# A change to a kernel

A Trainium2 kernel in Tile for eight cores. Each change is traced through the code before it is run; then its result is given, and at the end why.

## The inputs

From the reference program:

~~~python
D_MODEL = 1024
BATCH = 1
SEQ = 2048
DEPTH = 2
CHUNK = 64
HEAD_DIM = 64
RMS_EPS = 1e-6
ATTN_SCALE = HEAD_DIM ** -0.5
A_HEADS = 4
A_V_DIM = 2 * HEAD_DIM
A_QK = A_HEADS * 2 * HEAD_DIM
A_WIDTH = A_HEADS * A_V_DIM
A_Q_BLOCK = 128
B_HEADS = 8
B_KV_HEADS = 2
B_GROUP = B_HEADS // B_KV_HEADS
B_WIDTH = B_HEADS * HEAD_DIM
B_KV = B_KV_HEADS * HEAD_DIM
WINDOW = 128
WINDOW_CHUNKS = WINDOW // CHUNK
T5_BUCKETS = 32
T5_MAX_DIST = 128
C_HEADS = 16
C_WIDTH = C_HEADS * HEAD_DIM
C_LEFT_CHUNKS = 8
C_BAND = (C_LEFT_CHUNKS + 1) * CHUNK
C_REL_CLIP = 128
EVEN_SIZES = (A_QK, A_QK, A_WIDTH, A_WIDTH, B_WIDTH, B_KV, B_KV, B_WIDTH)
EVEN_IN = 2 * A_QK + 2 * A_WIDTH + 2 * B_WIDTH + 2 * B_KV
EVEN_OUT = A_WIDTH + B_WIDTH
ODD_IN = 4 * C_WIDTH
N_EVEN = (DEPTH + 1) // 2
N_ODD = DEPTH // 2
kernel_name = 'chunk_causal_hybrid_diffattn_swa_chunkattn'
_drawn_inputs = setup_float32
def setup_float32(seed: int = 0) -> dict:
    key = jax.random.key(0)
    ks = jax.random.split(key, 12)
    def nrm(k, shape, scale):
        return jax.random.normal(k, shape, jnp.float32) * scale
    return {
        'x': nrm(ks[0], (BATCH, SEQ, D_MODEL), 1.0),
        'norm_g': 1.0 + nrm(ks[1], (DEPTH, D_MODEL), 0.02),
        'final_g': 1.0 + nrm(ks[2], (D_MODEL,), 0.02),
        't5_table': nrm(ks[3], (T5_BUCKETS, A_HEADS + B_HEADS), 0.2),
        'w_in_even': nrm(ks[4], (N_EVEN, D_MODEL, EVEN_IN), D_MODEL ** -0.5),
        'w_out_even': nrm(ks[5], (N_EVEN, EVEN_OUT, D_MODEL), EVEN_OUT ** -0.5),
        'lam_params': nrm(ks[6], (N_EVEN, 4, HEAD_DIM), 0.1),
        'subln_g': 1.0 + nrm(ks[7], (N_EVEN, A_V_DIM), 0.02),
        'sinks': nrm(ks[8], (N_EVEN, B_HEADS), 0.5),
        'w_in_odd': nrm(ks[9], (N_ODD, D_MODEL, ODD_IN), D_MODEL ** -0.5),
        'w_out_odd': nrm(ks[10], (N_ODD, C_WIDTH, D_MODEL), C_WIDTH ** -0.5),
        'c_rel_bias': nrm(ks[11], (N_ODD, C_HEADS, 2 * C_REL_CLIP + 1), 0.2),
    }
def setup_float32(seed=0):
    import zlib
    import numpy as np
    out = dict(_drawn_inputs(seed))
    spreads = {}
    factors = {'norm_g': 4.019, 'final_g': 7.758, 'subln_g': 8.0, 'sinks': 64.0, 'c_rel_bias': 7.612}
    for name, (base, spread) in spreads.items():
        noise = np.random.default_rng([zlib.crc32(name.encode()), seed]).standard_normal(out[name].shape)
        drawn = base * np.exp(spread * noise) if base else spread * noise
        out[name] = jnp.asarray(drawn.astype(out[name].dtype))
    for name, factor in factors.items():
        out[name] = (out[name] * factor).astype(out[name].dtype)
    return out
def setup_inputs():
    return {k: jnp.asarray(v).astype(jnp.bfloat16) for k, v in setup_float32(0).items()}
~~~

## The kernel

This version passes the check below. Parts that the changes do not touch are left out, as marked.

~~~python
import math
from contextlib import ExitStack
import numpy as np
import concourse.bass as bass
from concourse import mybir
from concourse.libnrt import ArmIdentity
from concourse.kernels.custom_comms.operand import get_peer_info
F16, BF, F32 = mybir.dt.float16, mybir.dt.bfloat16, mybir.dt.float32
AF, OP, AX, ET = mybir.ActivationFunctionType, mybir.AluOpType, mybir.AxisListType, mybir.EngineType
G = [list(range(8))]
NEG = -60000.0
EPS = 1e-6
# ... lines 13 to 33 left out
def kernel(tc, ins, outs):
# ... lines 35 to 39 left out
    PSUM = bass.MemoryType.PSUM
    V, S, T, P = nc.vector, nc.scalar, nc.tensor, nc.gpsimd
# ... lines 42 to 63 left out
    c_id = nc.inline_tensor(np.stack([np.eye(128), np.eye(128)[::-1]], 1).astype(f16), name="idn")
# ... lines 65 to 68 left out
    gat = [nc.dram_tensor(f"gat{b}", [8, 128, 1024], BF) for b in range(2)]
    def toep(d, h, w, n):
        full = d[:, :]
        return bass.AP(tensor=full.tensor, offset=0, ap=[[1, 128], [w, h], [1, n]])
    with (
        tc.tile_pool(name="po", bufs=2, space=PSUM) as po,
        tc.tile_pool(name="cst", bufs=1) as cst,
        tc.tile_pool(name="reg", bufs=1) as reg,
        tc.tile_pool(name="wk", bufs=2) as wk,
    ):
        ps = {}
        def psum_narrow():
# ... lines 81 to 83 left out
            ps["one"] = ps["stack"].enter_context(tc.tile_pool(name="pn", bufs=6, space=PSUM, reuse_waits="tile"))
        def psum_wide():
            ps["stack"].close()
            ps["stack"] = ExitStack()
            ps["two"] = ps["stack"].enter_context(tc.tile_pool(name="pw", bufs=2, space=PSUM, reuse_waits="tile"))
            ps["one"] = ps["stack"].enter_context(tc.tile_pool(name="pn", bufs=2, space=PSUM, reuse_waits="tile"))
        def bank(shape, dt=F32):
            return ps["two"].tile(shape, dt, name="bank", tag="bank")
        def one(shape, dt=F32):
            return ps["one"].tile(shape, dt, name="one", tag="one")
        def rev(ap):
            return bass.AP(tensor=ap.tensor, offset=ap.offset + 127, ap=[*ap.ap[:-1], [-1, 128]])
        psum_narrow()
        def small(shape, dt=F32):
            return po.tile(shape, dt, name="sm", tag="o")
        def bc(ap, n=128):
            return ap.broadcast_to([128, n])
        ij = cst.tile([128, 2, 128], F16, name="ij")
        idn, J = ij[:, 0, :], ij[:, 1, :]
        wrm = cst.tile([128, 512], F16, name="wrm")
        P.memset(wrm[:], 0.0)
        mhalf = cst.tile([128, 4], F32, name="mhalf")
        P.memset(mhalf[:], -0.5)
        warm = cst.tile([128, 4], F32, name="warm")
        S.activation(out=warm[:], in_=mhalf[:], func=AF.Exp)
# ... lines 109 to 114 left out
        def check_rows(ls, n, vt, np_, name):
# ... lines 116 to 128 left out
            fl = wk.tile([1, 1], mybir.dt.int32, name=name, tag="ckf")
            V.tensor_copy(out=fl[:], in_=pf[:])
            return fl
        def ok_of(fl):
            return nc.values_load(fl[0:1, 0:1], engines=[ET.PE, ET.Activation, ET.DVE, ET.Pool, ET.SP], min_val=0, max_val=128)
        def shift_of(rm, n, name):
            pc = small([128, 16])
            T.matmul(pc[:, 0:n], lhsT=ones[:], rhs=rm, start=True, stop=True)
            c = cst.tile([128, 1], F32, name=name)
            V.tensor_reduce(out=c[:], in_=pc[:, 0:n], axis=AX.X, op=OP.add)
            V.tensor_scalar(out=c[:], in0=c[:], scalar1=-1.0 / (128 * n), scalar2=None, op0=OP.mult)
            return c
        wo = cst.tile([128, 8, 1024], BF, name="wo")
        xres = cst.tile([128, 2, 1024], BF, name="xres")
# ... lines 143 to 145 left out
        wi = {s: reg.tile([128, 8, 1024], BF, name=f"wi{s}", offset=16384 * o) for s, o in ((1, 0), (2, 1))}
        def rstd_of(ss, n, scale, name):
            t = wk.tile([128, 4], F32, name=name + "t", tag="rst")
            r = wk.tile([128, 4], F32, name=name + "r", tag="rsr", bufs=3)
            P.tensor_scalar(out=t[:, :n], in0=ss, scalar1=scale, scalar2=EPS, op0=OP.mult, op1=OP.add)
            P.tensor_tensor(out=r[:, :n], in0=t[:, :n], in1=mhalf[:, :n], op=OP.pow)
            return r
        with tc.tile_pool(name="l0", bufs=1) as l0:
# ... lines 154 to 156 left out
            xh = reg.tile([128, 1024], BF, name="xh", offset=73728)
            xns = [reg.tile([128, 1024], F16, name=f"xn{i}", offset=75776 + 2048 * i) for i in range(4)]
            wB = l0.tile([128, 8, 1280], BF, name="wB")
            hTB = l0.tile([128, 8, 384], F16, name="hTB")
# ... lines 161 to 201 left out
            nc.scalar.dma_start(out=t5h[:], in_=ins["t5_table"][:, bass.ds(hd, 1)])
            nc.scalar.dma_start(out=ohAt[:], in_=c_ohA[bass.ds(par, 1), :, :].rearrange("o a b -> (o a) b"))
# ... lines 204 to 210 left out
            nc.sync.dma_start(out=xres[:], in_=ins["x"][0, bass.ds(pid * 256, 256), :].rearrange("(t p) d -> p t d", p=128))
            nc.sync.dma_start(out=xh[:], in_=ins["x"][0, bass.ds(((pid + 7) % 8) * 256 + 128, 128), :])
            nc.sync.dma_start(out=mkAt[:], in_=c_mkA[bass.ds(par, 1), :, :].rearrange("o a b -> (o a) b"))
# ... lines 214 to 216 left out
            nc.sync.dma_start(out=kB[64:66, :, :], in_=c_mkB[bass.ds(pid, 1)].rearrange("o r k n -> (o r) k n"))
            for i in range(0, 2080, 512):
                n = min(512, 2080 - i)
                nc.sync.dma_start(out=zv[:, i:i + n], in_=wrm[:, 0:n])
            nc.sync.dma_start(out=wB[:], in_=w0[:, 2048:3328].rearrange("(t p) c -> p t c", p=128))
            P.memset(vA[:, :, :, 128:130], 1.0)
            P.memset(kB[0:64, :, 320:384], 0.0)
            P.memset(vB[:, :, :, 64:65], 2.0)
# ... lines 225 to 231 stand in the diff
            g0 = l0.tile([128, 8], F32, name="g0")
            V.tensor_copy(out=g0[:], in_=pgm[:])
            psA = small([1, 512])
            T.matmul(psA[:], lhsT=t5h[:], rhs=ohAt[:], start=True, stop=True)
            farA = l0.tile([1, 1], F32, name="farA")
            V.tensor_copy(out=farA[:], in_=psA[:, 0:1])
            V.tensor_scalar(out=vtA[:], in0=psA[:], scalar1=farA[:], scalar2=None, op0=OP.subtract)
            nc.sync.dma_start(out=dA[:, :], in_=vtA[:])
            psB = small([8, 320])
# ... lines 241 to 251 left out
            V.tensor_tensor(out=BA[:], in0=BAr[:], in1=mkAt[:], op=OP.add)
            nc.sync.dma_start(out=BB[:, :, 0:192], in_=toep(dB, 8, 320, 192))
            P.memset(BB[:, :, 192:256], NEG)
            P.memset(BB[64:128, :, 128:192], NEG)
            P.memset(BB[0:64, :, 0:64], NEG)
            xcnt = [0]
            def norm_tiles(srcs, dve=()):
                xl = []
                n = len(srcs)
                ss = wk.tile([128, 4], F32, name="ss", bufs=3)
                for i in range(n):
                    if i in dve:
                        V.tensor_tensor_reduce(out=xns[(xcnt[0] + i) % 4][:], in0=srcs[i], in1=srcs[i], scale=1.0, scalar=0.0, op0=OP.mult, op1=OP.add, accum_out=ss[:, i:i + 1])
                    else:
                        S.activation(out=xns[(xcnt[0] + i) % 4][:], in_=srcs[i], func=AF.Square, accum_out=ss[:, i:i + 1])
                rs = rstd_of(ss[:, 0:n], n, 1.0 / 1024, "rx")
                for i in range(n):
                    t = xns[xcnt[0] % 4]
                    xcnt[0] += 1
                    V.tensor_scalar(out=t[:], in0=srcs[i], scalar1=rs[:, i:i + 1], scalar2=None, op0=OP.mult)
                    xl.append(t)
                return xl
            def transp(xl, dst, lo):
                n = len(xl) * 128
                per = 4 if n <= 256 else 2
                for dp in range(8 // per):
                    pt = one([128, per, n], F16)
                    for k in range(per):
                        for t, xn in enumerate(xl):
                            d = dp * per + k
                            T.transpose(pt[:, k, t * 128:(t + 1) * 128], xn[:, d * 128:(d + 1) * 128], idn)
                    for k in range(per):
                        d = dp * per + k
                        if dp % 2:
                            S.activation(out=dst(d), in_=pt[:, k, lo:n], func=AF.Copy, scale=g0[:, d:d + 1])
                        else:
                            V.tensor_scalar(out=dst(d), in0=pt[:, k, lo:n], scalar1=g0[:, d:d + 1], scalar2=None, op0=OP.mult)
            def projA(c):
# ... lines 290 to 297 left out
                S.copy(out=kA[:, bass.ds(par, 1), 2 * c:2 * c + 2, :].rearrange("p o j k -> p (o j k)"), in_=pk[:])
                V.tensor_copy(out=vA[:, bass.ds(par, 1), 2 * c:2 * c + 2, 0:128].rearrange("p o j k -> p (o j) k"), in_=pv[:])
                if c < 2:
                    V.tensor_copy(out=kS[:, cs], in_=pk[:])
            xp = norm_tiles([xa[:, i, :] for i in (0, 1)], (1,))
            for c in range(4):
                transp(xp, lambda d: hT[:, d, c * 256:(c + 1) * 256], 0)
                if c < 3:
                    xp = norm_tiles([xa[:, 2 * c + 2 + i, :] for i in range(2)])
                projA(c)
            with tc.collective(replica_groups=G, shared_outs=[kA[:], vA[:]], sems=1, stream="kv") as cc:
                for arm in tc.SwitchCoreId([ET.Pool], n=128):
                    r = arm.logical % 8
                    pr = r % 2
                    cc.remote_dma(kA[:, pr], kA[:, pr], remote_sem=cc.sems[0], **route(arm, r, r ^ 1, False))
                    cc.remote_dma(vA[:, pr], vA[:, pr], remote_sem=cc.sems[0], **route(arm, r, r ^ 1, True))
                cc.wait_inc(cc.sems[0], 16, acquire=[kA[:], vA[:]])
            sub = l0.tile([128, 128], F32, name="sub")
            V.tensor_scalar(out=sub[:], in0=sgl[:], scalar1=0.4, scalar2=None, op0=OP.mult)
            lpp = l0.tile([128, 2, 64], F32, name="lpp")
            V.tensor_tensor(out=lpp[:], in0=lpt[:, :, 0, :], in1=lpt[:, :, 1, :], op=OP.mult)
            lps = l0.tile([128, 2], F32, name="lps")
            V.tensor_reduce(out=lps[:], in_=lpp[:], axis=AX.X, op=OP.add)
            lpe = l0.tile([128, 2], F32, name="lpe")
# ... lines 322 to 327 stand in the diff
                for d in range(8):
                    T.matmul(pq[:], lhsT=wA[:, d, 0, :], rhs=hT[:, d, cs], start=(d == 0), stop=(d == 7))
                V.tensor_scalar(out=qA[:, cs], in0=pq[:], scalar1=0.125, scalar2=None, op0=OP.mult)
            def a_gate(c):
                pg = one([128, 4, 128])
                for t in range(4):
                    j = c * 4 + t
                    for d in range(8):
                        T.matmul(pg[:, t, :], lhsT=hT[:, d, j * 128:(j + 1) * 128], rhs=wA[:, d, 3, :], start=(d == 0), stop=(d == 7))
                th = wk.tile([128, 4, 128], F32, name="th", tag="th", bufs=1)
                S.activation(out=th[:], in_=pg[:], func=AF.Tanh, scale=0.5)
                V.scalar_tensor_tensor(out=th[:], in0=th[:], scalar=1.0, in1=pg[:], op0=OP.add, op1=OP.mult)
                P.tensor_tensor(out=gA[:, c * 4:(c + 1) * 4, :], in0=th[:], in1=sub[:].unsqueeze(1).broadcast_to([128, 4, 128]), op=OP.mult)
            with tc.manual_schedule(engines={ET.PE}):
# ... lines 342 to 344 left out
                for m in range(2):
                    sm = one([128, 512])
                    T.matmul(sm[:], lhsT=qA[m * 64:m * 64 + 64, 0:128], rhs=kS[m * 64:m * 64 + 64, :], start=True, stop=True)
                    V.tensor_reduce(out=rmA[:, m:m + 1], in_=sm[:], axis=AX.X, op=OP.max)
                a_gate(0)
                ncA = shift_of(rmA[:], 2, "ncA")
                a_gate(1)
            S.activation(out=EBA[:], in_=rev(BA[:].rearrange("p (a q) -> p a q", a=3)), func=AF.Exp)
# ... lines 353 to 360 stand in the diff
            for tl in (wo, wi[1], wi[2]):
                P.tensor_copy(out=tl[:, 0, 0:1], in_=vA[:, 0, 0, 0:1])
            nc.sync.dma_start(out=wo[:], in_=ins["w_out_even"][0].rearrange("(t p) c -> p t c", p=128))
            ld_w1(1)
            ld_w1(2)
            wi[0] = reg.tile([128, 8, 1024], BF, name="wi0", offset=32768)
            wi[3] = reg.tile([128, 8, 1024], BF, name="wi3", offset=49152)
            wo1 = reg.tile([128, 8, 1024], BF, name="wo1", offset=65536)
            ld_w1(0)
            ld_w1(3)
            nc.sync.dma_start(out=wo1[:], in_=ins["w_out_odd"][0].rearrange("(t p) c -> p t c", p=128))
            def b_q(ct):
                pq = one([128, 256])
                for d in range(8):
                    T.matmul(pq[:], lhsT=wB[:, d, ct * 128:(ct + 1) * 128], rhs=hTB[:, d, 64:320], start=(d == 0), stop=(d == 7))
                for e in range(2):
# ... lines 377 to 379 left out
                    if ct % 2 == 0:
                        V.tensor_scalar(out=dst, in0=src, scalar1=0.125, scalar2=None, op0=OP.mult)
                    else:
                        S.mul(out=dst, in_=src, mul=0.125)
            def b_k():
                pk = one([128, 320])
# ... lines 386 to 397 left out
            def b_g(b):
                pg = one([128, 512])
                for d in range(8):
                    T.matmul(pg[:], lhsT=hTB[:, d, 64 + b * 128:192 + b * 128], rhs=wB[:, d, 768:1280], start=(d == 0), stop=(d == 7))
                th = wk.tile([128, 512], F32, name="thB", tag="th", bufs=1)
# ... lines 403 to 405 left out
            def b_sample():
                for kv in range(2):
                    sp = one([128, 2, 256])
# ... lines 409 to 419 left out
            def b_st(u):
                b, kv = units[u]
                st = bank([128, 2, 4, 128])
# ... lines 423 to 425 left out
                pt = wk.tile([128, 2, 4, 128], BF, name="ptB", tag="pt", bufs=4)
                S.activation(out=pt[:], in_=st[:], func=AF.Exp)
                V.tensor_tensor(out=pt[:], in0=pt[:], in1=EBB[:, kv], op=OP.mult)
                return pt
            mixBs = [hTB[:].rearrange("p d q -> p (d q)")[:, b * 512:(b + 1) * 512] for b in range(2)]
            def b_fin(o4, es, ls, gate, mix):
                V.scalar_tensor_tensor(out=ls.unsqueeze(2), in0=es.unsqueeze(2), scalar=2.0, in1=o4[:, :, 64:65], op0=OP.mult, op1=OP.add)
# ... lines 433 to 435 left out
                V.tensor_tensor(out=tb[:], in0=o4[:, :, 0:64], in1=l4[:].unsqueeze(2).broadcast_to([128, 4, 64]), op=OP.mult)
                V.tensor_tensor(out=mix, in0=tb[:].rearrange("p a b -> p (a b)"), in1=gate, op=OP.mult)
            def b_pv(u, pt):
                b, kv = units[u]
                o4 = po.tile([128, 4, 65], F32, name="o4", tag="o")
                for i in range(4):
                    T.matmul(o4[:, i, :], lhsT=pt[:, 0, i, :], rhs=vB[:, b, kv, :], start=True, stop=False)
                    T.matmul(o4[:, i, :], lhsT=pt[:, 1, i, :], rhs=vB[:, b + 1, kv, :], start=False, stop=True)
                b_fin(o4, esB[:, kv * 4:kv * 4 + 4], lsB[:, u * 4:u * 4 + 4], gB[:, b, kv * 256:(kv + 1) * 256], mixBs[b][:, kv * 256:(kv + 1) * 256])
            def b_out(b):
                pt = small([128, 4, 128], F16)
                for ct in range(4):
                    T.transpose(pt[:, ct, :], mixBs[b][:, ct * 128:(ct + 1) * 128], idn)
                S.copy(out=mixTB[:, :, b * 128:(b + 1) * 128], in_=pt[:])
            def b_slow():
                qv = qB[:].rearrange("p k b i q -> p (k b i q)")
# ... lines 452 to 482 stand in the diff
                            T.matmul(o4[:, i, :], lhsT=pt[:, 1, i, :], rhs=vv[:, b + 1, bass.ds(kv * 65, 65)], start=False, stop=True)
                        ls = wk.tile([128, 4], F32, name="lsS", tag="mxB", bufs=4)
                        b_fin(o4, es[:], ls[:], gB[:, b, bass.ds(kv * 256, 256)], mixBs[b][:, bass.ds(kv * 256, 256)])
                for b in range(2):
                    b_out(b)
            psum_wide()
            ao = {}
            def a_qk(dst, m, kb, qs):
                T.matmul(dst, lhsT=kA[m * 64:m * 64 + 64, kb % 2, kb // 2, :], rhs=qA[m * 64:m * 64 + 64, qs], start=True, stop=True, skip_group_check=True)
            def a_st(j, c):
# ... lines 493 to 495 left out
                st = bank([128, 2, 4, 128])
                for x in range(n):
                    for m in range(2):
                        a_qk(st[:, m, x, :], m, 4 * c + x, slice(j * 128, (j + 1) * 128))
                pt = wk.tile([128, 2, 4, 128], BF, name="ptA", tag="pt", bufs=4)
                S.activation(out=pt[:, :, 0:n, :], in_=st[:, :, 0:n, :], func=AF.Exp, bias=ncA[:])
                x0 = max(0, near0 - 4 * c)
                if x0 < n:
                    o = 4 * c + x0 - (2 * j - 1)
                    V.tensor_tensor(out=pt[:, :, x0:n, :], in0=pt[:, :, x0:n, :], in1=EBA[:, o:o + n - x0, :].unsqueeze(1).broadcast_to([128, 2, n - x0, 128]), op=OP.mult)
# ... lines 506 to 516 left out
            def a_fin(o2, ls, gate, ma):
# ... lines 518 to 529 left out
                rs = rstd_of(so[:], 1, 1.0 / 128, "ro")
# ... lines 531 to 536 left out
            def a_slow():
# ... lines 538 to 541 left out
                with tc.For_i(0, 8) as j:
# ... lines 543 to 545 left out
                    for m in range(2):
                        mp = slice(m * 64, m * 64 + 64)
                        mx = wk.tile([128, 2], F32, name="amx", tag="amx")
                        nm = wk.tile([128, 1], F16, name="anm", tag="anm")
                        for gi in range(2):
                            sp = bank([128, 2, 512])
# ... lines 552 to 557 left out
                        for gi in range(2):
                            st = bank([128, 8, 128])
# ... lines 560 to 579 left out
            with tc.manual_schedule(engines={ET.PE}):
# ... lines 581 to 589 left out
                fl = check_rows(lsA[:].rearrange("p a b -> p (a b)"), 16, vtA[:], 1, "okA")
# ... lines 591 to 594 left out
            okA = ok_of(fl)
            with tc.If(okA < 128):
                a_slow()
            with tc.collective(replica_groups=G, shared_outs=[aR[:]], sems=1, stream="a2a") as cc:
                inc = cc.remote_dma_broadcast_einops(aR[:], aS[:], remote_sem=cc.sems[0], rearrange="R p S f -> S p R f")
                cc.wait_inc(cc.sems[0], inc, acquire=[aR[:]])
            with tc.manual_schedule(engines={ET.PE}):
# ... lines 602 to 605 left out
                b_g(1)
                bst = [b_st(0), b_st(1)]
                b_pv(0, bst[0])
                bst.append(b_st(2))
                b_pv(1, bst[1])
                bst.append(b_st(3))
                b_pv(2, bst[2])
                b_pv(3, bst[3])
# ... lines 614 to 622 stand in the diff
            P.memset(BC[64:128, :, 192:256], NEG)
            x1 = l1.tile([128, 2, 1024], F32, name="x1")
            g1 = l1.tile([128, 1024], BF, name="g1")
            nc.sync.dma_start(out=g1[:], in_=ins["norm_g"][1:2, :].broadcast_to([128, 1024]))
            gf = l1.tile([128, 1024], BF, name="gf")
            nc.sync.dma_start(out=gf[:], in_=ins["final_g"].rearrange("(o d) -> o d", o=1).broadcast_to([128, 1024]))
            kC = [l1.tile([128, 8, 256], F16, name=f"kC{i}") for i in range(3)]
            vC = [l1.tile([128, 2, 16, 65], F16, name=f"vC{i}") for i in range(3)]
            qC = l1.tile([128, 8, 256], F16, name="qC")
            EBC = l1.tile([128, 2, 2, 8, 128], BF, name="EBC")
# ... lines 633 to 635 left out
            gC = l1.tile([128, 2, 1024], F16, name="gC")
            hT1 = l1.tile([128, 8, 256], F16, name="hT1")
            mixT = hT1
            fin = xres
            nc.sync.dma_start(out=mr[:], in_=c_mrC[bass.ds(pid, 1), :].broadcast_to([128, 2]))
            P.memset(M0[:], 0.0)
            P.memset(M0[64:128, 0:64], NEG)
            for t in range(2):
                P.tensor_scalar(out=MR[:, t, :], in0=ones[:], scalar1=mr[:, t:t + 1], scalar2=None, op0=OP.mult)
            P.memset(vC[2][:, :, :, 64:65], 2.0)
            def add_norm(py, xin, gain, xout, dst, name):
                ss = wk.tile([128, 4], F32, name="ss", bufs=3)
                xg = (gC[:].rearrange("p a b -> p (a b)") if name == "r1" else wo[:, 0:2, :].rearrange("p a b -> p (a b)")).bitcast(F32)
                hs = [slice(half * 512, (half + 1) * 512) for half in range(2)]
                for half in range(2):
# ... lines 651 to 681 stand in the diff
                    else:
                        V.tensor_copy(out=dst, in_=pt[:])
            def c_v(b):
                for half in range(2):
                    pv = one([128, 512])
                    for d in range(8):
                        T.matmul(pv[:], lhsT=hT1[:, d, b * 128:(b + 1) * 128], rhs=wi[2][:, d, half * 512:(half + 1) * 512], start=(d == 0), stop=(d == 7))
                    dst = vC[2][:, b, half * 8:half * 8 + 8, 0:64]
                    if half:
                        V.tensor_copy(out=dst, in_=pv[:].rearrange("p (h e) -> p h e", h=8))
                    else:
                        S.copy(out=dst, in_=pv[:].rearrange("p (h e) -> p h e", h=8))
            def c_qk(wt, dst, scale):
                for hp in range(0, 8, 2):
                    pk = one([128, 2, 256])
                    for e in range(2):
                        for d in range(8):
                            T.matmul(pk[:, e, :], lhsT=wt[:, d, (hp + e) * 128:(hp + e + 1) * 128], rhs=hT1[:, d, :], start=(d == 0), stop=(d == 7))
                    if hp % 4 == 0:
# ... lines 701 to 713 stand in the diff
                    for arm in tc.SwitchCoreId([ET.Pool], n=128):
                        r = arm.logical % 8
                        for tl, pat in ((kC, "p h k -> p (h k)"), (vC, "p b h e -> p (b h e)")):
                            for k in (1, 2):
                                src = zv[:, :] if tl is vC and r + k > 7 else tl[2][:].rearrange(pat)
                                cc.remote_dma(tl[2 - k][:].rearrange(pat), src, remote_sem=cc.sems[0], **route(arm, r, (r + k) % 8, k == 2))
                    cc.wait_inc(cc.sems[0], 32, acquire=outs_)
# ... lines 721 to 734 stand in the diff
            fifth = {0: 4, 1: 5}
            def kc(kb, hp, e):
                return kC[kb // 2][e * 64:e * 64 + 64, hp, (kb % 2) * 128:(kb % 2 + 1) * 128]
            def qc(b, hp, e):
                return qC[e * 64:e * 64 + 64, hp, b * 128:(b + 1) * 128]
            def c_st(g, i):
                b, hf = grp[g]
                st = bank([128, 2, 4, 128])
                hp = hf * 4 + i - 1
                ents = [(fifth[b], hf * 4 + x) for x in range(4)] if i == 0 else [(kb, hp) for kb in main[b]]
                for x, (kb, h_) in enumerate(ents):
                    for e in range(2):
                        T.matmul(st[:, e, x, :], lhsT=kc(kb, h_, e), rhs=qc(b, h_, e), start=True, stop=True, skip_group_check=True)
                pt = wk.tile([128, 2, 4, 128], BF, name="ptC", tag="p5" if i == 0 else "pt", bufs=4)
                S.activation(out=pt[:], in_=st[:], func=AF.Exp, bias=ncC[:])
                if i == 0:
                    V.tensor_tensor(out=pt[:], in0=pt[:], in1=EBC[:, 1, :, hf * 4:hf * 4 + 4, :], op=OP.mult)
                else:
                    V.memset(pt[0:64, :, 0, 64:128], 0.0)
                    V.tensor_tensor(out=pt[:, :, 3, :], in0=pt[:, :, 3, :], in1=EBC[:, 0, :, hp, :], op=OP.mult)
# ... lines 755 to 769 left out
            def c_fin(b, hg, o4):
# ... lines 771 to 774 left out
                V.tensor_tensor(out=tb[:], in0=o4[:, :, 0:64], in1=l4[:].unsqueeze(2).broadcast_to([128, 4, 64]), op=OP.mult)
                mx = wk.tile([128, 256], F16, name="mixC", tag="mixC", bufs=3)
                V.tensor_tensor(out=mx[:], in0=tb[:].rearrange("p a b -> p (a b)"), in1=gC[:, b, hg * 256:(hg + 1) * 256], op=OP.mult)
                c_tq.append((step[0], b, hg, mx))
            c_tq, step = [], [0]
            def c_tr():
                _, b, hg, mx = c_tq.pop(0)
                pt = small([128, 2, 128], F16)
# ... lines 783 to 796 stand in the diff
                vv = [v[:].rearrange("p b h e -> p b (h e)") for v in vC]
                bv = BC[:].rearrange("p h s -> p (h s)")
                with tc.For_i(0, 8) as hp:
                    o2 = po.tile([128, 2, 65], F32, name="o2c", tag="o")
                    qt = wk.tile([128, 128], F16, name="qts", tag="qts", bufs=1)
                    V.tensor_copy(out=qt[:], in_=qv[:, bass.ds(hp * 256 + b * 128, 128)])
                    kt = wk.tile([128, 3, 256], F16, name="kts", tag="hn")
                    for t in range(3):
                        V.tensor_copy(out=kt[:, t, :], in_=kv_[t][:, bass.ds(hp * 256, 256)])
                    for e in range(2):
                        ep = slice(e * 64, e * 64 + 64)
# ... lines 808 to 810 left out
                        def add(dst, i, tr):
                            kb = b + i
                            ts = ([(M0[:], idn)] if i == 0 else []) + ([(MR[:, kb // 2, :], idn)] if kb < 4 else [])
                            ts += [(bv[:, bass.ds(hp * 512 + e * 256 + (i - 3) * 128, 128)], J)] if i >= 3 else []
                            for tl, perm in ts:
                                T.matmul(dst, lhsT=tl if tr else perm, rhs=perm if tr else tl, start=False, stop=True, skip_group_check=True)
                        sp = bank([128, 5, 128])
                        for i in range(5):
                            T.matmul(sp[:, i, :], lhsT=qs, rhs=kk(b + i), start=True, stop=True, skip_group_check=True)
                            add(sp[:, i, :], i, False)
                        nm = wk.tile([128, 1], F16, name="cnm", tag="cnm")
                        V.tensor_reduce(out=nm[:], in_=sp[:].rearrange("p a b -> p (a b)"), axis=AX.X, op=OP.max, negate=True)
                        st = bank([128, 5, 128])
                        for i in range(5):
                            T.matmul(st[:, i, :], lhsT=kk(b + i), rhs=qs, start=True, stop=True, skip_group_check=True)
                            add(st[:, i, :], i, True)
                            T.matmul(st[:, i, :], lhsT=bc(nm[:]), rhs=idn, start=False, stop=True, skip_group_check=True)
                        pt = wk.tile([128, 5, 128], BF, name="ptS", tag="pt", bufs=4)
                        S.activation(out=pt[:], in_=st[:], func=AF.Exp)
                        for i in range(5):
                            kb = b + i
                            T.matmul(o2[:, e, :], lhsT=pt[:, i, :], rhs=vv[kb // 2][:, kb % 2, bass.ds(hp * 130 + e * 65, 65)], start=(i == 0), stop=(i == 4))
                    l2 = wk.tile([128, 2], F32, name="l2c")
                    V.reciprocal(out=l2[:].unsqueeze(2), in_=o2[:, :, 64:65])
                    tb = wk.tile([128, 2, 64], F32, name="tbc", tag="tb")
                    V.tensor_tensor(out=tb[:], in0=o2[:, :, 0:64], in1=l2[:].unsqueeze(2).broadcast_to([128, 2, 64]), op=OP.mult)
                    mx = wk.tile([128, 128], F16, name="mixS", tag="mixC", bufs=3)
                    V.tensor_tensor(out=mx[:], in0=tb[:].rearrange("p a b -> p (a b)"), in1=gC[:, b, bass.ds(hp * 128, 128)], op=OP.mult)
                    pt = small([128, 128], F16)
# ... lines 840 to 861 stand in the diff
                    if c_tq and c_tq[0][0] <= step[0] - 2:
# ... lines 863 to 908 stand in the diff
~~~

## The check

Each version is built for the chip and then run in the instruction-level simulator with its race detector on. The run must end, and the outputs must be finite and agree with the reference within bounds. A version can fail by a data race, a semaphore race, a deadlock, NaN or inf, wrong values, a read of memory that it has not written, or a refusal by the build. The simulator fills memory that was never written with NaN and refuses most reads of bytes that still belong to an earlier tile. Tile gives a tile its slot at its first write; tiles of one tag take their slots in the order in which the code first writes them, while other ready work may be reordered; a deadlock over slots is found when the kernel is built.

## Change 1, to the kernel above

~~~diff
--- before.py
+++ after.py
@@ -225,7 +225,7 @@
             P.memset(vB[64:128, 2, :, :], 0.0)
             V.memset(qB[64:66], 1.0)
             pw = one([128, 512])
-            for i in range(20):
+            for i in range(26):
                 T.matmul(pw[:], lhsT=wrm[:, 0:128], rhs=wrm[:], start=True, stop=True)
             pgm = small([128, 8])
             T.matmul(pgm[:], lhsT=g8[:], rhs=idn[0:8, 0:8], start=True, stop=True)
@@ -322,6 +322,8 @@
             S.activation(out=lpe[:], in_=lps[:], func=AF.Exp)
             lam = l0.tile([128, 1], F32, name="lam")
             V.scalar_tensor_tensor(out=lam[:], in0=lpe[:, 0:1], scalar=0.2, in1=lpe[:, 1:2], op0=OP.add, op1=OP.subtract)
+            xb = norm_tiles([xh[:], xres[:, 0, :], xres[:, 1, :]])
+            transp(xb, lambda d: hTB[:, d, 0:320], 64)
             def q_proj(c):
                 cs = slice(c * 512, (c + 1) * 512)
                 pq = one([128, 512])
@@ -353,8 +355,6 @@
             for kv in range(2):
                 for blk in range(2):
                     S.activation(out=EBB[:, kv, blk], in_=rev(BB[:, kv * 4:kv * 4 + 4, blk * 128:(blk + 1) * 128]), func=AF.Exp)
-            xb = norm_tiles([xh[:], xres[:, 0, :], xres[:, 1, :]])
-            transp(xb, lambda d: hTB[:, d, 0:320], 64)
             w1 = ins["w_in_odd"][0]
             def ld_w1(s):
                 nc.sync.dma_start(out=wi[s][:], in_=w1[:, s * 1024:(s + 1) * 1024].rearrange("(t p) c -> p t c", p=128))
@@ -452,31 +452,34 @@
                 kv_ = kB[:].rearrange("p k n -> p (k n)")
                 bv = BB[:].rearrange("p h s -> p (h s)")
                 vv = vB[:].rearrange("p t k e -> p t (k e)")
+                w = [one([128, 512]) for _ in range(2)]
                 with tc.For_i(0, 2) as kv:
                     for b in range(2):
                         def bias(i, lo, n):
                             return bv[:, bass.ds(kv * 1024 + i * 256 + lo, n)]
-                        sp = bank([128, 4, 256])
+                        mx = wk.tile([128, 4], F32, name="mxB", tag="mxB", bufs=4)
                         for i in range(4):
-                            T.matmul(sp[:, i, 0:192], lhsT=qv[0:66, bass.ds(kv * 1024 + b * 512 + i * 128, 128)], rhs=kv_[0:66, bass.ds(kv * 384 + b * 128, 192)], start=True, stop=False)
-                            T.matmul(sp[:, i, 0:192], lhsT=J, rhs=bias(i, 0, 192), start=False, stop=True)
+                            if i % 2 == 0:
+                                sp = w[i // 2][:].rearrange("p (a n) -> p a n", a=2)
+                            T.matmul(sp[:, i % 2, 0:192], lhsT=qv[0:66, bass.ds(kv * 1024 + b * 512 + i * 128, 128)], rhs=kv_[0:66, bass.ds(kv * 384 + b * 128, 192)], start=True, stop=False)
+                            T.matmul(sp[:, i % 2, 0:192], lhsT=J, rhs=bias(i, 0, 192), start=False, stop=True)
+                            if i % 2 == 1:
+                                V.tensor_reduce(out=mx[:, i - 1:i + 1], in_=sp[:, :, 0:192], axis=AX.X, op=OP.max)
                         es = wk.tile([128, 4], F32, name="esS", tag="mxB", bufs=4)
                         V.tensor_tensor(out=es[:], in0=snk[:, bass.ds(kv * 4, 4)], in1=nsB[:, bass.ds(kv * 4, 4)], op=OP.add)
-                        mx = wk.tile([128, 4], F32, name="mxB", tag="mxB", bufs=4)
-                        V.tensor_reduce(out=mx[:], in_=sp[:, :, 0:192], axis=AX.X, op=OP.max)
                         V.tensor_tensor(out=mx[:], in0=mx[:], in1=es[:], op=OP.max)
                         nm = wk.tile([128, 4], F16, name="nmB", tag="nmB", bufs=4)
                         V.tensor_scalar(out=nm[:], in0=mx[:], scalar1=-1.0, scalar2=None, op0=OP.mult)
                         V.tensor_tensor(out=es[:], in0=es[:], in1=nm[:], op=OP.add)
                         S.activation(out=es[:], in_=es[:], func=AF.Exp)
-                        st = bank([128, 2, 4, 128])
+                        pt = wk.tile([128, 2, 4, 128], BF, name="ptB", tag="pt", bufs=4)
                         for blk in range(2):
-                            T.matmul(st[:, blk], lhsT=kv_[0:66, bass.ds(kv * 384 + b * 128 + blk * 128, 128)], rhs=qv[0:66, bass.ds(kv * 1024 + b * 512, 512)], start=True, stop=True, skip_group_check=True)
+                            st = w[blk][:].rearrange("p (a n) -> p a n", a=4)
+                            T.matmul(w[blk][:], lhsT=kv_[0:66, bass.ds(kv * 384 + b * 128 + blk * 128, 128)], rhs=qv[0:66, bass.ds(kv * 1024 + b * 512, 512)], start=True, stop=True, skip_group_check=True)
                             for i in range(4):
-                                T.matmul(st[:, blk, i, :], lhsT=bias(i, blk * 128, 128), rhs=J, start=False, stop=True, skip_group_check=True)
-                                T.matmul(st[:, blk, i, :], lhsT=bc(nm[:, i:i + 1]), rhs=idn, start=False, stop=True, skip_group_check=True)
-                        pt = wk.tile([128, 2, 4, 128], BF, name="ptB", tag="pt", bufs=4)
-                        S.activation(out=pt[:], in_=st[:], func=AF.Exp)
+                                T.matmul(st[:, i, :], lhsT=bias(i, blk * 128, 128), rhs=J, start=False, stop=True, skip_group_check=True)
+                                T.matmul(st[:, i, :], lhsT=bc(nm[:, i:i + 1]), rhs=idn, start=False, stop=True, skip_group_check=True)
+                            S.activation(out=pt[:, blk], in_=st, func=AF.Exp)
                         o4 = po.tile([128, 4, 65], F32, name="o4s", tag="o")
                         for i in range(4):
                             T.matmul(o4[:, i, :], lhsT=pt[:, 0, i, :], rhs=vv[:, b, bass.ds(kv * 65, 65)], start=True, stop=False)
@@ -614,9 +617,6 @@
                 fl = check_rows(lsB[:], 16, vtB[:], 8, "okB")
                 b_out(0)
                 b_out(1)
-            okB = ok_of(fl)
-            with tc.If(okB < 128):
-                b_slow()
         with tc.tile_pool(name="l1", bufs=1) as l1:
             BC = l1.tile([128, 16, 256], F16, name="BC")
             nc.sync.dma_start(out=BC[:], in_=toep(dC, 16, 384, 256))
@@ -651,31 +651,36 @@
                     V.tensor_tensor(out=xout[half], in0=py[half], in1=xin[:, hs[half]], op=OP.add)
                     S.activation(out=dst[:, hs[half]], in_=xout[half], func=AF.Square, accum_out=ss[:, half:half + 1])
                 for half in range(2):
-                    V.tensor_tensor(out=xg[:, hs[half]], in0=xout[half], in1=gain[:, hs[half]], op=OP.mult)
+                    V.scalar_tensor_tensor(out=xg[:, hs[half]], in0=xout[half], scalar=32.0, in1=gain[:, hs[half]], op0=OP.mult, op1=OP.mult)
                 sq = wk.tile([128, 4], F32, name="sq")
-                P.tensor_tensor(out=sq[:, 0:1], in0=ss[:, 0:1], in1=ss[:, 1:2], op=OP.add)
-                rs = rstd_of(sq[:, 0:1], 1, 1.0 / 1024, name)
+                P.tensor_scalar(out=sq[:, 0:1], in0=ss[:, 0:1], scalar1=ss[:, 1:2], scalar2=1024 * EPS, op0=OP.add, op1=OP.add)
+                rs = wk.tile([128, 4], F32, name=name + "r", tag="rsr", bufs=3)
+                P.tensor_tensor(out=rs[:, 0:1], in0=sq[:, 0:1], in1=mhalf[:, 0:1], op=OP.pow)
                 V.tensor_scalar(out=dst[:, hs[0]], in0=xg[:, hs[0]], scalar1=rs[:, 0:1], scalar2=None, op0=OP.mult)
                 S.activation(out=dst[:, hs[1]], in_=xg[:, hs[1]], func=AF.Copy, scale=rs[:, 0:1])
             hns = []
             psum_narrow()
             pys = [[one([128, 512]) for half in range(2)] for b in range(2)]
-            with tc.manual_schedule(engines={ET.PE}):
+            def o_proj():
                 for cts in ((4, 5, 6, 7), (0, 1, 2, 3)):
                     for b in range(2):
                         for half in range(2):
                             for ct in cts:
                                 lhsT = aR[:, 2 * ct + b, :] if ct < 4 else mixTB[:, ct - 4, b * 128:(b + 1) * 128]
                                 T.matmul(pys[b][half][:], lhsT=lhsT, rhs=wo[:, ct, half * 512:(half + 1) * 512], start=(ct == 4), stop=(ct == 3))
-            for b in range(2):
+            okB = ok_of(fl)
+            with tc.manual_schedule(engines={ET.PE}):
+                o_proj()
+            with tc.If(okB < 128):
+                b_slow()
+                o_proj()
+            def h1T(b):
                 hn = wk.tile([128, 1024], F16, name="hn", tag="hn")
                 add_norm([y[:] for y in pys[b]], xres[:, b, :], g1, [x1[:, b, 0:512], x1[:, b, 512:1024]], hn[:], "r1")
-                hns.append(hn)
-            def h1T(b):
                 for half in range(2):
-                    pt = one([128, 4, 128], F16)
+                    pt = small([128, 4, 128], F16)
                     for d in range(4):
-                        T.transpose(pt[:, d, :], hns[b][:, (half * 4 + d) * 128:(half * 4 + d + 1) * 128], idn)
+                        T.transpose(pt[:, d, :], hn[:, (half * 4 + d) * 128:(half * 4 + d + 1) * 128], idn)
                     dst = hT1[:, half * 4:half * 4 + 4, b * 128:(b + 1) * 128]
                     if half:
                         S.copy(out=dst, in_=pt[:])
@@ -701,13 +706,13 @@
                         V.tensor_scalar(out=dst[:, hp:hp + 2, :], in0=pk[:], scalar1=scale, scalar2=None, op0=OP.mult)
                     else:
                         S.mul(out=dst[:, hp:hp + 2, :], in_=pk[:], mul=scale)
-            for a in range(2):
-                for e in range(2):
-                    S.activation(out=EBC[:, a, e], in_=rev(BC[:].rearrange("p (x e) s -> p x e s", e=2)[:, :, e, a * 128:(a + 1) * 128]), func=AF.Exp)
             h1T(0)
             c_v(0)
             h1T(1)
             c_qk(wi[1], kC[2], 1.0)
+            for a in range(2):
+                for e in range(2):
+                    S.activation(out=EBC[:, a, e], in_=rev(BC[:].rearrange("p (x e) s -> p x e s", e=2)[:, :, e, a * 128:(a + 1) * 128]), func=AF.Exp)
             def halo():
                 outs_ = [kC[0][:], kC[1][:], vC[0][:], vC[1][:]]
                 with tc.collective(replica_groups=G, shared_outs=outs_, sems=1, stream="halo") as cc:
@@ -721,14 +726,25 @@
             c_v(1)
             halo()
             c_qk(wi[0], qC, 0.125)
+            def c_gate(b, half):
+                hs = slice(half * 512, (half + 1) * 512)
+                pg = one([128, 512])
+                for d in range(8):
+                    T.matmul(pg[:], lhsT=hT1[:, d, b * 128:(b + 1) * 128], rhs=wi[3][:, d, hs], start=(d == 0), stop=(d == 7))
+                th = wk.tile([128, 512], F32, name="thC", tag="th", bufs=1)
+                S.activation(out=th[:], in_=pg[:], func=AF.Tanh, scale=0.5)
+                V.scalar_tensor_tensor(out=gC[:, b, hs], in0=th[:], scalar=1.0, in1=pg[:], op0=OP.add, op1=OP.mult)
             rmC = l1.tile([128, 16], F32, name="rmC")
-            for hq in range(2):
-                for e in range(2):
-                    sm = one([128, 4, 128])
-                    for x in range(4):
-                        T.matmul(sm[:, x, :], lhsT=qC[e * 64:e * 64 + 64, hq * 4 + x, 0:128], rhs=kC[2][e * 64:e * 64 + 64, hq * 4 + x, 0:128], start=True, stop=True)
-                    V.tensor_reduce(out=rmC[:, hq * 8 + e * 4:hq * 8 + e * 4 + 4], in_=sm[:], axis=AX.X, op=OP.max)
-            ncC = shift_of(rmC[:], 16, "ncC")
+            with tc.manual_schedule(engines={ET.PE}):
+                for hq in range(2):
+                    for e in range(2):
+                        sm = one([128, 4, 128])
+                        for x in range(4):
+                            T.matmul(sm[:, x, :], lhsT=qC[e * 64:e * 64 + 64, hq * 4 + x, 0:128], rhs=kC[2][e * 64:e * 64 + 64, hq * 4 + x, 0:128], start=True, stop=True)
+                        V.tensor_reduce(out=rmC[:, hq * 8 + e * 4:hq * 8 + e * 4 + 4], in_=sm[:], axis=AX.X, op=OP.max)
+                c_gate(0, 0)
+                ncC = shift_of(rmC[:], 16, "ncC")
+                c_gate(0, 1)
             psum_wide()
             grp = [(b, hf) for b in range(2) for hf in range(2)]
             main = {0: (0, 1, 2, 3), 1: (1, 2, 3, 4)}
@@ -783,14 +799,15 @@
                 for e in range(2):
                     T.transpose(pt[:, e, :], mx[:, e * 128:(e + 1) * 128], idn)
                 V.tensor_copy(out=mixT[:, hg * 2:hg * 2 + 2, b * 128:(b + 1) * 128], in_=pt[:])
+            def c_proj_half(b, half):
+                py = one([128, 512])
+                for d in range(8):
+                    T.matmul(py[:], lhsT=mixT[:, d, b * 128:(b + 1) * 128], rhs=wo1[:, d, half * 512:(half + 1) * 512], start=(d == 0), stop=(d == 7))
+                return py[:]
+            def c_norm(b, ys):
+                add_norm(ys, x1[:, b, :], gf, ys, fin[:, b, :], "r2")
             def c_proj(b):
-                pys = []
-                for half in range(2):
-                    py = one([128, 512])
-                    for d in range(8):
-                        T.matmul(py[:], lhsT=mixT[:, d, b * 128:(b + 1) * 128], rhs=wo1[:, d, half * 512:(half + 1) * 512], start=(d == 0), stop=(d == 7))
-                    pys.append(py[:])
-                add_norm(pys, x1[:, b, :], gf, pys, fin[:, b, :], "r2")
+                c_norm(b, [c_proj_half(b, 0), c_proj_half(b, 1)])
             def c_slow(b):
                 qv = qC[:].rearrange("p h q -> p (h q)")
                 kv_ = [k[:].rearrange("p h q -> p (h q)") for k in kC]
@@ -840,22 +857,24 @@
                     T.transpose(pt[:], mx[:], idn)
                     V.tensor_copy(out=mixT[:, bass.ds(hp, 1), b * 128:(b + 1) * 128].rearrange("p o q -> p (o q)"), in_=pt[:])
             def c_send(b):
+                engs = [ET.Pool, ET.SP] + ([ET.Activation] if b else [])
                 with tc.collective(replica_groups=G, shared_outs=[gat[b][:, :, :]], sems=7, stream=f"gath{b}") as cc:
-                    for arm in tc.SwitchCoreId([ET.Pool, ET.SP], n=128):
+                    for arm in tc.SwitchCoreId(engs, n=128):
                         r = arm.logical % 8
                         if r > 0:
                             cc.remote_dma(gat[b][r], fin[:, b, :], remote_sem=cc.sems[r - 1], **route(arm, r, 0, False))
                         else:
                             cc.wait_entry_barrier(synchronizes=[])
                             nc.sync.dma_start(out=out[0, b * 128:(b + 1) * 128, :], in_=fin[:, b, :])
-                            for rr in range(1, 8):
+                            for rr in (1, 3, 5, 7, 4, 2, 6):
+                                q = nc.scalar if b and rr in (2, 5, 6) else nc.sync
                                 cc.wait_inc(cc.sems[rr - 1], 8, acquire=[gat[b][rr]])
-                                nc.sync.dma_start(out=out[0, rr * 256 + b * 128:rr * 256 + (b + 1) * 128, :], in_=gat[b][rr])
+                                q.dma_start(out=out[0, rr * 256 + b * 128:rr * 256 + (b + 1) * 128, :], in_=gat[b][rr])
             cp_, p5 = [], {}
             def c_pop():
                 g, i, pt = cp_.pop(0)
                 c_pv(g, i, p5[g], pt)
-            def c_group(g):
+            def c_group(g, extra={}):
                 for i in range(1, 5):
                     cp_.append((g, i, c_st(g, i)))
                     step[0] += 1
@@ -863,46 +882,37 @@
                         c_tr()
                     if len(cp_) > 2:
                         c_pop()
+                    if i in extra:
+                        extra[i]()
             def c_check(b):
                 return check_rows(lsC[:, b, :], 16, vtC[:], 16, f"okC{b}")
-            def c_finish(b, ok):
-                ok = ok_of(ok)
-                with tc.If(ok < 128):
-                    c_slow(b)
-                    c_proj(b)
-                c_send(b)
             def drain():
                 while cp_:
                     c_pop()
                 while c_tq:
                     c_tr()
-            def c_gate(b):
-                for half in range(2):
-                    hs = slice(half * 512, (half + 1) * 512)
-                    pg = one([128, 512])
-                    for d in range(8):
-                        T.matmul(pg[:], lhsT=hT1[:, d, b * 128:(b + 1) * 128], rhs=wi[3][:, d, hs], start=(d == 0), stop=(d == 7))
-                    th = wk.tile([128, 512], F32, name="thC", tag="th", bufs=1)
-                    S.activation(out=th[:], in_=pg[:], func=AF.Tanh, scale=0.5)
-                    V.scalar_tensor_tensor(out=gC[:, b, hs], in0=th[:], scalar=1.0, in1=pg[:], op0=OP.add, op1=OP.mult)
+            hold = {}
             with tc.manual_schedule(engines={ET.PE}):
-                c_gate(0)
                 for g in range(4):
                     p5[g] = c_st(g, 0)
-                c_gate(1)
                 c_group(0)
-                c_group(1)
-                c_group(2)
+                c_group(1, {1: lambda: c_gate(1, 0), 3: lambda: c_gate(1, 1)})
+                c_group(2, {3: lambda: hold.update(f=c_check(0))})
                 drain()
-            ok = c_check(0)
+            ok = ok_of(hold["f"])
+            with tc.If(ok < 128):
+                c_slow(0)
             with tc.manual_schedule(engines={ET.PE}):
-                c_proj(0)
-            c_finish(0, ok)
-            with tc.manual_schedule(engines={ET.PE}):
-                c_group(3)
+                ys = []
+                c_group(3, {1: lambda: ys.append(c_proj_half(0, 0)), 2: lambda: ys.append(c_proj_half(0, 1)), 3: lambda: c_norm(0, ys)})
                 drain()
-            ok = c_check(1)
+            c_send(0)
+            fl = c_check(1)
             with tc.manual_schedule(engines={ET.PE}):
                 c_proj(1)
-            c_finish(1, ok)
+            ok = ok_of(fl)
+            with tc.If(ok < 128):
+                c_slow(1)
+                c_proj(1)
+            c_send(1)
             ps["stack"].close()
~~~

### Trace

1. The hunks in order.
 - Warm-up matmuls go from 20 to 26 into `pw`.
 - `xb` norms and transposes into `hTB` move ahead of `q_proj` and `a_gate` (`xns`, `xh`, tag `one`).
 - `b_slow` replaces `bank` tiles with two `one` tiles `w`; order inside tag `mxB` changes.
 - `okB` and the call of `b_slow` leave the `l0` block.
 - `add_norm` folds 1/1024 into a factor 32.
 - `o_proj` becomes a function; `b_slow` and a second `o_proj` stand inside `l1`.
 - `h1T` uses `small` and makes its own `hn`.
 - `EBC` exps move later; `c_gate(b, half)` and the `rmC` loop go under a manual PE order.
 - `c_proj` is split. `c_send` adds Activation for b=1 and reorders receivers.
 - `c_group` takes `extra`; the tail is reordered.

2. Warm-up: every trip has `start=True, stop=True` into one 2 KiB bank, from `wrm`, set by `P.memset(wrm[:], 0.0)`. Six more trips change nothing but time.

3. Early `hTB`. Does `xns` rotation break? `xcnt` is 8 after the four pairs, so `xb` takes xn0, xn1, xn2; the earlier readers are the `transp` calls of chunks 2 and 3, ordered by tile dependencies. `xh` at 73728 lies inside `wo1` (65536 to 81920), but `wo1` is created and loaded later in the code, after both old and new positions. `pt` is [128, 2, 384] F16, 1536 bytes, one bank. `lo=64` to n=384 gives 320 columns, matching `hTB[:, d, 0:320]`. `g0` is written before. Closed.

4. `b_slow` arithmetic. For i=0,1 `sp` is w[0] viewed [128, 2, 256]; for i=2,3 it is w[1]. Reduces at i=1 write mx[:, 0:2], at i=3 mx[:, 2:4]: all four columns are filled before `V.tensor_tensor(out=mx[:] ...)`. Inside a bank, head i finishes its two-matmul group before the next `start=True`, so clearing bits of the whole bank, as the Trainium skill's PSUM page describes, loses no open sum. In the score part the 512-column matmul with `start=True` precedes eight adds with `start=False` in that bank. The old readers of w[0] are the reduces, whose result feeds `nm`. Numerically sound.

5. PSUM count at the new call. `psum_narrow()` gives `pn` with `bufs=6`; `pys` holds 4, `w` takes 2: six exactly. `o4s` and `b_out` use `po`, 2 slots. 6 + 2 = 8 banks. `w` has no later reader than the loop, so `c_v` can reuse it. `h1T` now takes `small`, so it takes no slot of `pn`. No slot shortage in PSUM.

6. SBUF life of what `b_slow` touches. The removed lines stood at the indentation of the body of `with tc.tile_pool(name="l0", bufs=1) as l0:`. The new call
 `with tc.If(okB < 128):` / `b_slow()` / `o_proj()`
 stands inside `with tc.tile_pool(name="l1", bufs=1) as l1:`, which opens at the indentation of `l0`, so `l0` has closed. Which operands are `l0` tiles? `hTB = l0.tile([128, 8, 384], F16, name="hTB")` is printed. `mixBs` are views of `hTB`: columns 0:512 and 512:1024 of its flat row. `b_slow` writes `mixBs[b][:, bass.ds(kv * 256, 256)]` through `b_fin` and reads them in `b_out(b)` by `T.transpose(pt[:, ct, :], mixBs[b][...], idn)`. The homes of `qB`, `kB`, `vB`, `BB`, `gB`, `snk` are in lines left out; `hTB` alone is enough for the question.

7. Do the bytes get new owners? Before the new If, the code has already written `l1` tiles: BC (16·256·2 = 8192 bytes) by DMA and memset, g1 and gf (2048 each) by DMA, M0, MR and `vC[2][..., 64:65]` by Pool. `l1` opens after `l0` closes and takes its space from what `l0` returned; `wB` alone was 8·1280·2 = 20480 bytes, `hTB` 6144. The `l1` total of printed tiles is 8192 (BC) + 8192 (x1) + 4096 (g1, gf) + 12288 (kC) + 12480 (vC) + 4096 (qC) + 8192 (EBC) + 4096 (gC) + 4096 (hT1) + 64 (rmC) = 65792 bytes. It is far larger than `hTB`. Exact addresses are not printed, so which `l1` tile falls on `hTB` stays open.

8. Could the scheduler order this correctly? A tile's release depends on all its accessors. The last accessors of `hTB` are now inside the If. An `l1` tile on returned space may take its slot only after the release. So the DMA into BC, or another early `l1` write, waits for the end of `b_slow`. That If is one discrete unit and comes after those writes in the code. If earlier instructions must be placed before the conditional, the release waits on the If and the If waits on the writes: a cycle over slots, found at build. If instead the release was fixed when `l0` closed, `b_slow` reads and writes bytes that belong to `l1` tiles. The printed lines contain no third copy of `mixBs` that would avoid both.

9. Does the fast path avoid this? The If body is traced whatever `okB` is, so accessors enter the dependency record at build. A check value of 128 would only spare the simulator's run of the body. Nothing printed closes the fault at build.

10. `add_norm`: (sum + 1024·EPS)^-0.5 · 32 equals (sum/1024 + EPS)^-0.5. Pool reads only SBUF (`ss`, `mhalf`). `xg` for r1 lives in `gC`, 4096 bytes as F32 1024; `c_gate` writes `gC` later, after the norms. Closed.

11. `hT1` and `mixT` are one buffer. `c_gate(1, ·)` in group 1 reads columns 128:256; `c_tr` writes b=0, columns 0:128. b=1 writes come after group 2 begins, later than the gates. Closed.

12. `c_check(0)` in group 2 at i=3: pending entries start as g1 i3, i4; pops at i=1 and i=2 finish group 1, so `lsC[:, 0, :]` is full. Group 3: the two projection halves hold both `one` slots of the wide layout until `c_norm` at i=3; `c_pv` outputs are not shown in full, but nothing printed in that group asks for a third. `gC` for b=1 is ready.

13. `c_send(1)`: Activation joins the switch and issues for rr 2, 5, 6; each semaphore keeps its own increment of 8 and its own `wait_inc`. How `wait_inc` binds to queues is not printed; no collision of increments appears.

14. Ranking. The one fault that stands is `b_slow` using `hTB` after `l0` closed, with `l1` tiles written between. It is met at build, before any arithmetic. The likeliest form is a slot cycle: the `l1` writes need the release of `l0`, which needs the later If. A stale-tile read is the second form. The forecast is a deadlock.

Verdict before the run: it deadlocks (chance of passing: 14 in 100).

### Result

The version passed the check.

## Why change 1 passed

A near version deadlocked:

~~~text
concourse.bass_interp.DeadlockException: Deadlock detected!
Tile one_2081 (needed by I-2068, BassTileLoopBlock from kernel.py::455) is waiting for a slot of tag 'one' (without tag= or offset=, a tile's tag is its name) of pool 'pn' (bufs=6); only 4 of that tag's slots are held (by one_2014, one_2015, one_2016, one_2017), but this control-flow block can't start until as many are free as its body uses.
If the tiles on a line above must be live at the same time, raise bufs= for their tag or give some of them another tag.
Core 0 deadlocked waiting for tile slot one_2081 (space=PSUM, bytes=262144, tag=Some("one_pn_2012")) in instruction I-2068
[cut]
~~~

From that version to this one:

~~~diff
--- before.py
+++ after.py
@@ -453,4 +453,5 @@
                 bv = BB[:].rearrange("p h s -> p (h s)")
                 vv = vB[:].rearrange("p t k e -> p t (k e)")
+                w = [one([128, 512]) for _ in range(2)]
                 with tc.For_i(0, 2) as kv:
                     for b in range(2):
@@ -460,5 +461,5 @@
                         for i in range(4):
                             if i % 2 == 0:
-                                sp = one([128, 2, 256])
+                                sp = w[i // 2][:].rearrange("p (a n) -> p a n", a=2)
                             T.matmul(sp[:, i % 2, 0:192], lhsT=qv[0:66, bass.ds(kv * 1024 + b * 512 + i * 128, 128)], rhs=kv_[0:66, bass.ds(kv * 384 + b * 128, 192)], start=True, stop=False)
                             T.matmul(sp[:, i % 2, 0:192], lhsT=J, rhs=bias(i, 0, 192), start=False, stop=True)
@@ -474,10 +475,10 @@
                         pt = wk.tile([128, 2, 4, 128], BF, name="ptB", tag="pt", bufs=4)
                         for blk in range(2):
-                            st = one([128, 4, 128])
-                            T.matmul(st[:], lhsT=kv_[0:66, bass.ds(kv * 384 + b * 128 + blk * 128, 128)], rhs=qv[0:66, bass.ds(kv * 1024 + b * 512, 512)], start=True, stop=True, skip_group_check=True)
+                            st = w[blk][:].rearrange("p (a n) -> p a n", a=4)
+                            T.matmul(w[blk][:], lhsT=kv_[0:66, bass.ds(kv * 384 + b * 128 + blk * 128, 128)], rhs=qv[0:66, bass.ds(kv * 1024 + b * 512, 512)], start=True, stop=True, skip_group_check=True)
                             for i in range(4):
                                 T.matmul(st[:, i, :], lhsT=bias(i, blk * 128, 128), rhs=J, start=False, stop=True, skip_group_check=True)
                                 T.matmul(st[:, i, :], lhsT=bc(nm[:, i:i + 1]), rhs=idn, start=False, stop=True, skip_group_check=True)
-                            S.activation(out=pt[:, blk], in_=st[:], func=AF.Exp)
+                            S.activation(out=pt[:, blk], in_=st, func=AF.Exp)
                         o4 = po.tile([128, 4, 65], F32, name="o4s", tag="o")
                         for i in range(4):
~~~

The tightest place is PSUM tag `one` around the moved `b_slow`. After `psum_narrow()` the pool `pn` has `bufs=6`, and `pys` holds four slots that stay live, because `o_proj()` follows `b_slow()` in the same If and `h1T` reads them later. Two slots remain. `w = [one([128, 512]) for _ in range(2)]` makes just two tiles, and both the score part and the transposed part use `w[i // 2]` and `w[blk]`, so the loop block needs exactly those two slots of `one`. With `po` at two, all eight banks are used.

The near version called `one` inside the body: two `sp` and two `st` for each of two `b`, eight tiles. That is a count of tiles, not of slots needed at once: the old body took four `bank` tiles from a pool with `bufs=2` and passed. The message states the rule: a control-flow block cannot start until as many slots are free as its body uses. It reports four of six held, by `one_2014` to `one_2017`, likely the four `pys` tiles, so two were free. The message gives no number for the body's need; since two free slots were not enough, it was above two.

Reuse of `w` is ordered: each `w[blk]` is overwritten only after its reduce, on which `nm` depends, and by the next trip after the exp into `pt[:, blk]`.

On a chip. No chip run of this version is shown, and a pass in the simulator leaves that open.

The trace in hindsight. Step 6 is right that `b_slow` now uses `hTB`, a tile of `l0`, after the `with` block of `l0` has ended. The failure is in what steps 7 to 9 drew from it: that a cycle or an overlap must follow, and that nothing closes this at build. Step 14 then ranked this as the one fault that stands and forecast a deadlock from it, which the run refutes. Step 8 set out two outcomes, a cycle or an overlap, without establishing either. It read `with tc.tile_pool(name="l0", bufs=1) as l0:` as a barrier on bytes at the call's place, yet step 7 granted that the addresses stay open. The run shows neither a cycle nor a stale read. The old version does not settle the point either: its output projection reads `mixTB` inside `l1`, but the home of `mixTB` is not printed. How closed pools' bytes are handed on is not printed, so the forecast rested on a guess.

Step 5 counted the six slots rightly, but never asked how many must be free before the loop block starts. Step 12 said two halves fill the wide layout's `one` slots, which agrees with `bufs=2`. The part of step 9 that holds is that the body is traced whatever `okB` is.

To carry over. When a call with a loop in it moves to where tiles of its PSUM tag that the loop body does not use are live, add the held slots to the slots that the loop body itself needs, as those must be free before the block starts; a body that uses no tile of that tag, made inside or outside the loop, needs none. Do not forecast a cycle from pool lifetimes whose addresses and release rule are not printed.
